# A change to a kernel

A Trainium2 kernel in raw Bass. Each change is traced through the code before it is run; then its result is given, and at the end why.

## The inputs

From the reference program:

~~~python
D_MODEL = 1024
BATCH = 1
SEQ = 512
DEPTH = 1
CHUNK = 64
N_META = 16
Q_BLOCK = 128
HEAD_DIM = 64
N_HEADS_FOX = 8
N_HEADS_SB = 8
WIDTH_FOX = N_HEADS_FOX * HEAD_DIM
WIDTH_SB = N_HEADS_SB * HEAD_DIM
D_FF = 2816
CONV_WIDTH = 3
EPS = 1e-6
SPLIT_SIZES = (WIDTH_FOX, WIDTH_FOX, WIDTH_FOX, N_HEADS_FOX,
               WIDTH_SB, WIDTH_SB, WIDTH_SB, D_MODEL, D_MODEL)
PROJ_WIDTH = sum(SPLIT_SIZES)
SPLIT_POINTS = tuple(sum(SPLIT_SIZES[:i + 1]) for i in range(len(SPLIT_SIZES) - 1))
PLE_DIM = 256
GLA_HEADS = 4
GLA_DK = 128
GLA_DV = 256
GLA_LOWRANK = 16
GLA_TAU = 16.0
GLA_CHUNK = 64
DSA_HEADS = 8
DSA_LATENT = 128
IDX_HEADS = 8
IDX_DIM = 64
TOPK_MAX = 256
REL_BUCKETS = 32
REL_MAX_DIST = 128
IN_SIZES = (
    GLA_HEADS * GLA_DK,
    GLA_HEADS * GLA_DK,
    GLA_HEADS * GLA_DV,
    GLA_HEADS * GLA_DV,
    GLA_LOWRANK,
    DSA_HEADS * DSA_LATENT,
    DSA_LATENT,
    IDX_HEADS * IDX_DIM,
    IDX_DIM,
    IDX_HEADS,
    2 * D_MODEL,
)
def setup_inputs(seed=0):
    out = dict(first_inputs(seed))
    for name, value in second_inputs(seed + 1).items():
        if name != "x":
            out[name + "_2"] = value
    return out
def setup_inputs(seed=0):
    import zlib
    import numpy as np
    out = dict(_drawn_inputs(seed))
    spreads = {}
    factors = {'conv_b': 3.174,
     'ffn1_norm_2': 4.269,
     'mix_norm_2': 2.676,
     'gla_alpha_b_2': 7.122,
     'gla_out_norm_2': 6.235,
     'ckv_norm_2': 8.0,
     'ffn2_norm_2': 5.075,
     'ple_norm_2': 8.0}
    for name, (base, spread) in spreads.items():
        noise = np.random.default_rng([zlib.crc32(name.encode()), seed]).standard_normal(out[name].shape)
        drawn = base * np.exp(spread * noise) if base else spread * noise
        out[name] = __import__('jax').numpy.asarray(drawn.astype(out[name].dtype))
    for name, factor in factors.items():
        out[name] = (out[name] * factor).astype(out[name].dtype)
    return out
~~~

## The kernel

This version passes the check below. Parts that the changes do not touch are left out, as marked.

~~~python
import math
from contextlib import ExitStack
import numpy as np
import concourse.bass as bass
from concourse import mybir
F32 = mybir.dt.float32
F32R = mybir.dt.float32r
I32 = mybir.dt.int32
ALU = mybir.AluOpType
ACT = mybir.ActivationFunctionType
AX = mybir.AxisListType
P = 128
D = 1024
KC = D // P
META = 16
SEQ = 512
T1 = SEQ + META
HALF = T1 // 2
BANK = 512
FF = 2816
FC = FF // P
# ... lines 22 to 29 left out
U_O = U_GATES + 8
U_WOUT = U_O + 4
U_UP = U_WOUT + 4
U_DOWN = U_UP + FC
U_END1 = U_DOWN + FC // 2
U_F1I = U_END1
U_F1O = U_F1I + FC
U_GQK = U_F1O + FC // 2
# ... lines 38 to 45 left out
U_DSAO = U_MG2 + 4
U_MIXO = U_DSAO + 4
U_F2I = U_MIXO + 4
# ... lines 49 to 52 left out
(G_PRE, G_MIX, G_FFN, G_POST, G_F1, G_MIX2, G_GLA, G_F2, G_PLE, G_FIN) = range(0, 80, 8)
# ... lines 54 to 58 left out
C_N = C_BF + 1
# ... lines 60 to 62 left out
    def up(self, ins):
        ins.then_inc(self.sem, 1)
        self.n += 1
        return self.n
    def wait(self, value=None):
        self.eng.wait_ge(self.sem, self.turn + (self.n if value is None else value))
    def enter(self, turns_done, per_turn):
        self.first, self.per = self.n, per_turn
# ... lines 71 to 77 left out
    both = [np.stack(cut[i:i + 2]) for i in range(0, len(cut), 2)]
# ... lines 79 to 135 left out
def build(nc, wstream, h0, fw, cvec, alpha_w, rel_bias, p2, ident_c, masks_c, gmask_c, onehot_c, out):
    n_units = wstream.shape[0]
    with ExitStack() as ctx:
        signals = {}
        def sig(name):
            if name not in signals:
                signals[name] = ctx.enter_context(nc.semaphore(name))
            return signals[name]
        place = {"at": 16512}
        def at(name, shape, dt=F32, offset=None):
            size = int(np.prod(shape[1:])) * 4
            if offset is None:
                offset = place["at"]
                place["at"] += (size + 31) // 32 * 32
            return nc.alloc_sbuf_tensor_at(name, list(shape), dt, offset=offset)
# ... lines 151 to 155 left out
        xhi = at("xhi", [P, KC, T1], F32R)
        xlo = at("xlo", [P, KC, T1], F32R)
        arena = place["at"]
# ... lines 159 to 162 left out
        cv = at("cv", [P, C_N])
# ... lines 164 to 167 left out
        temp = place["at"]
# ... lines 169 to 174 left out
        one_col = small[:, 0:1]
        neg_col = small[:, 1:2]
        eps_col = small[:, 2:3]
        ps = ctx.enter_context(nc.psum_tensor("ps", [P, 8 * BANK], F32))
        regions = ps[:].rearrange("p (r c) -> p r c", c=2 * BANK)
        LO = BANK - HALF
        def chunks1(b, n=2):
            return regions[:, 2 * b:2 * b + n, LO:LO + T1]
        def bank(i, n=1):
            return ps[:, i * BANK:(i + n) * BANK]
# ... lines 185 to 206 left out
        att = temp + 4 * T1 + 64
# ... lines 208 to 212 left out
        nident_r = at("nident_r", [P, P], F32R, offset=att + 16 * T1 + 5632)
        fox_p = [at(f"fox_p{i}", [P, T1], offset=gates_at + 4 * T1 * (11 + i)) for i in range(4)]
        assert 4 * T1 + 64 + 16 * T1 + 6144 <= room, room
# ... lines 216 to 221 stand in the diff
        mix = at("mix", [P, KC, SEQ], offset=x_at)
        x2hi = at("x2hi", [P, KC, SEQ], F32R, offset=x_at)
        x2lo = at("x2lo", [P, KC, SEQ], F32R, offset=x_at + 4 * KC * SEQ)
        sq = [at(f"sq{i}", [P, T1], offset=temp + 4 * T1 * i) for i in range(2)]
        nt = [at(f"nt{i}", [P, T1], offset=temp + 4 * T1 * (2 + i)) for i in range(3)]
        sq_sum = at("sq_sum", [P, T1], offset=temp + 4 * T1 * 8)
        root = [at(f"root{i}", [P, T1], offset=temp + 4 * T1 * (5 + i)) for i in range(3)]
        hhi = at("hhi", [P, FC, SEQ], F32R, offset=arena)
        hlo = at("hlo", [P, FC, SEQ], F32R, offset=arena + 4 * FC * SEQ)
# ... lines 231 to 236 stand in the diff
        outb = [at(f"outb{i}", [P, D], offset=arena + 4 * KC * SEQ + 4096 * i) for i in range(4)]
        assert room >= 19008, room
# ... lines 239 to 278 left out
        myh = at("myh", [P, 8, SEQ], F32R, offset=arena + 49152)
        myl = at("myl", [P, 8, SEQ], F32R, offset=arena + 65536)
        dt_ = [at(f"dt{i}", [P, 2, SEQ], offset=temp + 4096 * i) for i in range(2)]
# ... lines 282 to 300 left out
        SBI = [None]
# ... lines 302 to 337 left out
            return bank(4 + x)[:, 0:P * (FOX[n][1] + 1)]
        def fox_item(n, x):
# ... lines 340 to 345 stand in the diff
            return slice(64 * x, 64 * x + 64)
        def sb_width(n):
            return BANK if SBI[n] is not None else 5 * 64
        def stick_places(n, to):
# ... lines 350 to 356 left out
            every = to[:, c, 0:SEQ].rearrange("p (a b) -> p a b", b=2 * P)[:, :, 0:P]
# ... lines 358 to 368 left out
        def norm_places(n):
            T, at_ = NORMS[n]
            if T == T1:
                scale = regions[:, at_, LO:LO + T1]
                return scale, [slice(0, HALF), slice(HALF, T1)]
            return bank(at_), [slice(0, SEQ)]
# ... lines 375 to 383 stand in the diff
            sp.dma_start(cv[:], cvec).then_inc(sig("gains_in"), 16)
# ... lines 385 to 397 left out
        def _(pool):
# ... lines 399 to 413 left out
            with pool.Fori(1, n_units // 2) as i:
                for b in range(2):
# ... lines 416 to 418 left out
                    low_part(b, 3).then_inc(sig("lo_done"), 1)
# ... lines 420 to 426 stand in the diff
        def _(act):
# ... lines 428 to 434 left out
            def hi_of(u):
                if u < n_units:
                    weights_hi(u % 2, u // 2, u < 2)
            def rsqrt_of(total, share):
# ... lines 439 to 441 left out
                nc.scalar.activation(y, total, ACT.Ln, bias=eps_col, scale=share).then_inc(sig("log_done"), 1)
                act.wait_ge(sig("log_done"), n + 1)
                nc.scalar.activation(y, y, ACT.Exp, scale=-0.5).then_inc(sig("root_done"), 1)
# ... lines 445 to 478 stand in the diff
                rsqrt_of(norm_places(n)[0], 1.0 / D)
# ... lines 480 to 612 left out
            for m in range(8):
# ... lines 614 to 619 left out
                act.wait_ge(sig("y_sum"), m + 1)
# ... lines 621 to 629 stand in the diff
                act.wait_ge(sig("gate_ready"), i + (done + 1))
                if not first:
                    act.wait_ge(sig("prod"), i + done)
                return func(i)
            def conv_gate(i):
                nc.scalar.activation(gact[:], cg[:], ACT.Gelu_apprx_tanh).then_inc(sig("gate_act"), 1)
            def hidden_hi(i, unit0, done):
                b = (unit0 + 1) % 2
# ... lines 638 to 652 stand in the diff
                def silu(i):
                    nc.scalar.activation(gact[:], cg[:], ACT.Silu).then_inc(sig("gate_act"), 1)
                hi_of(unit0 + 2)
                hi_of(unit0 + 3)
                folded_root(n)
                act.wait_ge(sig("gate_ready"), done + 1)
                silu(0)
                act.wait_ge(sig("prod"), done + 1)
                nc.scalar.copy(hhi[:, 0:2, :], cvl[:]).then_inc(sig("hid_hi"), 1)
                with act.Fori(1, FC // 2) as i:
                    hidden_act(i, False, unit0, done, silu)
                    hidden_hi(i, unit0, done)
                for u in range(unit0 + FC, unit0 + FC + FC // 2 - 1):
                    hi_of(u + 2)
            swiglu(U_F1I, 1, 4)
            squares(hview, SEQ, lambda k: act.wait_ge(sig("down_evac"), KC + k + 1), U_GQK + 1)
            act.wait_ge(sig("unit_done"), U_GQK)
            act.dma_start(bucket[:], onehot_c).then_inc(sig("aux_in"), 16)
            act.dma_start(relb[:], rel_bias).then_inc(sig("aux_in"), 16)
# ... lines 672 to 678 stand in the diff
                    act.wait_ge(sig("evac2"), u - U_GQK)
            def side_out(u0, c, dst, src, func, scale=1.0):
# ... lines 681 to 787 left out
            for n in range(ND + 3):
# ... lines 789 to 801 left out
                if 0 <= m < ND:
# ... lines 803 to 816 stand in the diff
            raw_x(G_PLE, "down_evac", lambda k: 2 * KC + k + 1)
            hi_of(U_PLEG + 1)
# ... lines 819 to 828 left out
            nc.scalar.preload_act_table_set("natural_log_exp_and_others")
# ... lines 830 to 836 stand in the diff
                                     ).then_inc(sig("fin_ready"), 1)
            act.wait_ge(sig("total_done"), 9)
# ... lines 839 to 845 left out
        def _(dve):
# ... lines 847 to 849 left out
            def add_square(n, k):
# ... lines 851 to 857 stand in the diff
                n = roots[0]
# ... lines 859 to 873 left out
                step.wait()
                return y
            def norm():
# ... lines 877 to 896 stand in the diff
                return vec.tensor_tensor(dst, pair(src), scale, ALU.mult)
            def make_x(view, gain, T, base, xh=xhi, xl=xlo):
                scale = norm()
                for k in range(KC + 1):
                    if k < KC:
                        if k >= 3:
                            dve.wait_ge(sig("x_ready"), base + k - 2)
                        vec.scalar_tensor_tensor(out=nt[k % 3][:, 0:T], in0=view(k),
                                                 scalar=cv[:, gain + k:gain + k + 1], in1=scale,
                                                 op0=ALU.mult, op1=ALU.mult).then_inc(sig("nt_ready"), 1)
                    if k >= 1:
                        dve.wait_ge(sig("xhi_ready"), base + k)
                        vec.tensor_tensor(xl[:, k - 1, 0:T], nt[(k - 1) % 3][:, 0:T],
                                          xh[:, k - 1, 0:T].bitcast(F32), ALU.subtract
                                          ).then_inc(sig("x_ready"), 1)
            def add_normed(gain, T, first_token, base, mix, low=None):
                scale = norm()
                for k in range(KC + 1):
# ... lines 915 to 920 left out
                    if k >= 1:
                        step.wait(step.n - (1 if k < KC else 0))
                        hk = h[:, k - 1, first_token:first_token + T]
                        vec.tensor_tensor(hk, hk, nt[(k - 1) % 3][:, 0:T], ALU.add
                                          ).then_inc(sig("res_ready"), 1)
                    if low is not None and k >= 2:
# ... lines 927 to 933 stand in the diff
            dve.wait_ge(sig("gains_in"), 16)
            for k in range(KC):
                dve.wait_ge(sig("xhi_ready"), k + 1)
# ... lines 937 to 1086 left out
            for n in range(SB_STEPS):
# ... lines 1088 to 1100 left out
                if n < NS:
                    for x in range(2):
                        dve.wait_ge(sig("sb_l"), sb_item(n, x))
                        if n >= 1:
                            dve.wait_ge(sig("sb_acc"), sb_item(n - 1, x))
# ... lines 1106 to 1111 stand in the diff
            for m in range(8):
                if m % 2 == 0:
# ... lines 1114 to 1123 left out
                dve.wait_ge(sig("y_evac"), m + 1)
                vec.tensor_tensor(t0[:], t0[:], t1[:], ALU.add).then_inc(sig("y_sum"), 1)
# ... lines 1126 to 1146 stand in the diff
                            ins = vec.tensor_scalar(dst[:, c, :], src, wcol, bcol, ALU.mult, ALU.add)
                        else:
                            step.wait(step.n - 1)
                            ins = vec.scalar_tensor_tensor(out=dst[:, c, :], in0=src, scalar=wcol,
                                                           in1=dst[:, c, :], op0=ALU.mult, op1=ALU.add)
                        if tap == 2 and c == 1:
                            ins.then_inc(sig(done), 1)
                        else:
# ... lines 1155 to 1168 stand in the diff
                vec.tensor_tensor(cvl[:], cvl[:], gact[:], ALU.mult).then_inc(sig("prod"), 1)
                dve.wait_ge(sig("prod"), i + 1)
# ... lines 1171 to 1178 left out
            for m in range(KC):
                if m < KC - 1:
# ... lines 1181 to 1193 stand in the diff
                    gate, value = (2, 3) if first else (unit0 % 2, 1 - unit0 % 2)
                    dve.wait_ge(sig("unit_done"), i * 2 + (unit0 + 1))
# ... lines 1196 to 1203 left out
                    vec.tensor_tensor(cvl[:], cvl[:], gact[:], ALU.mult).then_inc(sig("prod"), 1)
# ... lines 1205 to 1367 left out
                vec.tensor_tensor(gc, gc, pair(bank(2 * (u % 2), 2)), ALU.mult).then_inc(sig("evac2"), 1)
# ... lines 1369 to 1437 left out
                vec.tensor_tensor(tc_[:], tc_[:], g1[:, 2 * c:2 * c + 2, :], ALU.add).then_inc(sig("my_ready"), 1)
# ... lines 1439 to 1441 left out
            for c in range(4):
                u = U_MIXO + c
                hc = h[:, 2 * c:2 * c + 2, META:T1]
                dve.wait_ge(sig("unit_done"), u + 1)
                vec.tensor_tensor(hc, hc, pair(bank(2 * (u % 2), 2)), ALU.add).then_inc(sig("evac2"), 1)
# ... lines 1447 to 1455 stand in the diff
                by_fold(sgp[:, 2 * i:2 * i + 2, :], bank(2 * (u % 2), 2)).then_inc(sig("pg_ready"), 1)
# ... lines 1457 to 1474 left out
        def _(pe):
            mm = nc.tensor.matmul
            norms = [1]
            def tile_products(slot, tile, places, xh, xl, first, last):
                cols = slice(tile * P, (tile + 1) * P)
                for p_, (w, xx) in enumerate(((whi, xh), (whi, xl), (wlo, xh))):
                    for dst, tok in places:
                        ins = mm(dst, w[slot][:, cols], xx(tok), start=first and p_ == 0, stop=last and p_ == 2,
                                 skip_group_check=True)
                return ins
            def places_of(b, c, T):
                if T == T1:
                    r = regions[:, 2 * b + c, :]
                    return [(r[:, LO:BANK], slice(0, HALF)), (r[:, BANK:BANK + HALF], slice(HALF, T1))]
                return [(bank(2 * b + c), slice(0, SEQ))]
            def unit(b, T, xh, xl, x_base=None, chunks=2, x_sig="x_ready", to=None):
                order = [(c, k) for c in range(chunks) for k in range(KC)]
                if x_base is not None:
                    order = [(c, k) for k in range(KC) for c in range(2)]
                for c, k in order:
                    if x_base is not None and c == 0:
                        pe.wait_ge(sig(x_sig), x_base + k + 1)
                    ins = tile_products(b, 2 * k + c, places_of(b if to is None else to, c, T),
                                        lambda tok: xh[:, k, tok], lambda tok: xl[:, k, tok],
                                        k == 0, k == KC - 1)
                ins.then_inc(sig("unit_done"), 1)
            def norm():
                n = norms[0]
# ... lines 1503 to 1513 stand in the diff
                    pe.wait_ge(sig("sq_done"), 8 * n + k + 1)
                    for tok in parts:
                        ins = mm(total[:, tok], one_col.to_broadcast([P, P]), sq[k % 2][:, tok],
                                 start=(k == 0), stop=(k == KC - 1))
                    ins.then_inc(sig("sq_used" if k < KC - 1 else "total_done"), 1)
            def wide_places(banks):
                r = regions[:, banks[0] // 2, :]
                return [(r[:, LO:BANK], slice(0, HALF)), (r[:, BANK:BANK + HALF], slice(HALF, T1))]
            def chunk_tile(u, c, k, banks):
                return tile_products(u % 2, 2 * k + c, wide_places(banks), lambda tok: xhi[:, k, tok],
                                     lambda tok: xlo[:, k, tok], k == 0, k == KC - 1)
            def v_tile(u0, j, k, banks):
                w = (u0 + k // 4) % 2
                cols, tok = slice((k % 4) * BANK, (k % 4 + 1) * BANK), v_tokens(j)
# ... lines 1528 to 1680 left out
            for n in range(SB_STEPS):
                if n < NS:
# ... lines 1683 to 1698 left out
                    else:
# ... lines 1700 to 1708 left out
                        for x in range(2):
                            for q, (head, i, _) in enumerate(SBI[n]):
                                col = 0 if q == 0 else BANK - P * (i + 1)
# ... lines 1712 to 1715 left out
                if m >= 0:
                    w, subs = sb_width(m), SBI[m] if SBI[m] is not None else [(0, 4, 0)]
                    tw = P if SBI[m] is not None else 64
                    for x in range(2):
                        pe.wait_ge(sig("sb_sp"), sb_item(m, x))
                        acc_, sp_ = bank(4 + 2 * (m % 2) + x), sb_p[x]
# ... lines 1722 to 1727 stand in the diff
                                         neg_col.to_broadcast([P, P]), later.to_broadcast([P, b, tw]), start=False,
                                         stop=False, skip_group_check=True)
# ... lines 1730 to 1766 left out
            for j in range(4):
                u = U_WOUT + j
                pe.wait_ge(sig("lo_done"), u + 1)
                if j >= 2:
                    pe.wait_ge(sig("mix_ready"), j - 1)
                else:
# ... lines 1773 to 1797 stand in the diff
                        pe.wait_ge(sig("lo_done"), unit0 + q + 1)
                    if k not in seen:
# ... lines 1800 to 1822 stand in the diff
                                                lambda tok: hid_row(hhi, row, tok), lambda tok: hid_row(hlo, row, tok),
                                                first and kk == 0, last and kk == 1)
# ... lines 1825 to 1836 left out
                for q in range(rest):
# ... lines 1838 to 1841 left out
                    two((unit0 + j) % 2, j, False, j == FC // 2 - 1).then_inc(sig("unit_done"), 1)
            def hid_row(t, row, tok):
# ... lines 1844 to 1852 stand in the diff
            pe.wait_ge(sig("down_evac"), KC)
            def swiglu(unit0, layer, order):
                done, b = layer * (FC // 2), unit0 % 2
                def units_of_pair(i, after):
                    pe.wait_ge(sig("lo_done"), i * 2 + (unit0 + 1))
                    if after:
                        pe.wait_ge(sig("gate_ready"), i + done)
                    unit(b, SEQ, x2hi, x2lo)
                    pe.wait_ge(sig("lo_done"), i * 2 + (unit0 + 2))
# ... lines 1862 to 1876 stand in the diff
                def one(b, i, wait_out, base=None):
                    pe.wait_ge(sig("lo_done"), i + (u0 + 1))
# ... lines 1879 to 2078 left out
            for k in range(KC):
                pe.wait_ge(sig("fin_ready"), k + 1)
                for j in range(2):
                    ins = turn(j, k)
# ... lines 2083 to 2089 stand in the diff
            ins.then_inc(sig("total_done"), 1)
            for j in (2, 3):
# ... lines 2092 to 2097 left out
def shape_constants():
    r, c = np.arange(P)[:, None], np.arange(P)[None, :]
    q = np.arange(META)[None, :]
    late = r - (P - META)
# ... lines 2102 to 2113 left out
    return np.eye(P, dtype=np.float32), masks.astype(np.float32), packed, onehot
# ... lines 2115 to 2126 left out
        args.append(nc.dram_tensor(name, a.shape, _mybir.dt.from_np(a.dtype), kind="ExternalInput").ap())
    for i, (shape, dtype) in enumerate(_OUTS):
# ... lines 2129 to 2133 left out
~~~

## The check

Each version is built for the chip and then run in the instruction-level simulator with its race detector on. The run must end, and the outputs must be finite and agree with the reference within bounds. A version can fail by a data race, a semaphore race, a deadlock, NaN or inf, wrong values, a read of memory that it has not written, or a refusal by the build. The simulator fills memory that was never written with NaN and refuses most reads of bytes that still belong to an earlier tile.

## Change 1, to the kernel above

~~~diff
--- before.py
+++ after.py
@@ -216,6 +216,7 @@
         sb_l = [at(f"sb_l{i}", [P, BANK], offset=att + 2048 * i) for i in range(2)]
         sb_p = [at(f"sb_p{i}", [P, BANK], offset=att + 4096 + 2048 * i) for i in range(2)]
         sb_a = [at(f"sb_a{i}", [P, BANK], offset=att + 16 * T1 + 2048 * i) for i in range(2)]
+        sb_s = [at(f"sb_s{i}", [P, 2 * P], offset=att + 16 * T1 + 6144 + 1024 * i) for i in range(2)]
         yhi, ylo = xhi, xlo
         mix1 = at("mix1", [P, KC, T1], offset=arena)
         yt = [at(f"yt{i}", [P, T1], offset=temp + 4 * T1 * i) for i in range(4)]
@@ -231,6 +232,10 @@
         cg = at("cg", [P, 2, SEQ], offset=temp)
         gact = at("gact", [P, 2, SEQ], offset=temp + 4096)
         cvl = at("cvl", [P, 2, SEQ], offset=temp + 8192)
+        up = at("up", [P, 2, T1], offset=temp + 12288)
+        fold1 = at("fold1", [P, T1], offset=temp + 16512)
+        first_up = at("first_up", [P, 4, T1], offset=arena + 4 * FC * SEQ + 24576)
+        sqa1 = at("sqa1", [P, KC, T1], offset=arena + 4 * FC * SEQ + 4096)
         fold = at("fold", [P, SEQ], offset=temp + 12672)
         sqa = at("sqa", [P, KC, SEQ], offset=arena + 24576)
         fin = at("fin", [P, KC, SEQ], offset=arena)
@@ -340,6 +345,10 @@
             return 2 * n + x if n else 1
         def sb_item(n, x):
             return 2 * n + x + 1
+        def has_sums(n):
+            return SBI[n] is not None and SBI[n][-1][1] >= 2
+        def sums_by(n, x):
+            return 2 * sum(1 for e in range(n) if has_sums(e)) + x + 1
         def o_bank(n):
             return bank(2 + n % 2)
         def rows_of(x):
@@ -375,9 +384,12 @@
         up0, f1, g2_, f2 = U_UP % 2, U_F1I % 2, U_GQK % 2, U_F2I % 2
         NORMS = [(T1, 2), (T1, 2 * up0), (T1, 2 * (1 - up0)), (SEQ, 2 * (1 - f1)), (SEQ, 2 * (1 - f1) + 1),
                  (SEQ, 2 * (1 - g2_)), (SEQ, 2 * (1 - f2) + 1), (SEQ, 6)]
-        BY_PE = [2]
-        BY_ADDING = [1, 3, 4, 5, 6, 7, 8]
-        FOLDED = [4, 6, 7]
+        LAST_BY_PE = [1, 3]
+        FOLDED = [2, 4, 6, 7]
+        def adds_before(n):
+            return sum(6 if e in LAST_BY_PE else 7 for e in range(1, n))
+        def hview(k):
+            return h[:, k, META:T1]
         block = ctx.enter_context(nc.Block())
         @block.sync
         def _(sp):
@@ -420,7 +432,7 @@
             for k in range(1, KC):
                 pool.wait_ge(sig("sq_done"), 8 * 8 + k + 1)
                 if k >= 2:
-                    pool.wait_ge(sig("sq_added"), 7 * BY_ADDING.index(8) + k - 1)
+                    pool.wait_ge(sig("sq_added"), adds_before(8) + k - 1)
                 nc.gpsimd.tensor_tensor(sq_sum[:, 0:SEQ], sq_sum[:, 0:SEQ], sq[k % 2][:, 0:SEQ], ALU.add
                                         ).then_inc(sig("sq_added"), 1)
         @block.scalar
@@ -445,34 +457,30 @@
             def squares(view, T, wait_source, late=None):
                 n = norms[0]
                 norms[0] += 1
-                if n != 2:
-                    nc.scalar.preload_act_table_set("natural_log_exp_and_others")
+                nc.scalar.preload_act_table_set("natural_log_exp_and_others")
                 for k in range(KC):
                     wait_source(k)
-                    dst = sq[k % 2]
-                    if n in BY_PE:
-                        if k >= 2:
-                            act.wait_ge(sig("sq_used"), 7 * BY_PE.index(n) + k - 1)
-                    elif k == 0:
-                        dst = sq_sum
-                    elif k >= 3:
-                        act.wait_ge(sig("sq_added"), 7 * BY_ADDING.index(n) + k - 2)
+                    dst = sq[k % 2] if k else sq_sum
+                    if k >= 3:
+                        act.wait_ge(sig("sq_added"), adds_before(n) + k - 2)
                     nc.scalar.activation(dst[:, 0:T], view(k), ACT.Square).then_inc(sig("sq_done"), 1)
-                if late is not None:
+                if late is not None and n not in LAST_BY_PE:
                     hi_of(late)
                 act.wait_ge(sig("total_done"), n + 1)
                 total, _ = norm_places(n)
                 rsqrt_of(total, 1.0 / D)
+                if late is not None and n in LAST_BY_PE:
+                    hi_of(late)
             def split_x(turn, x, T):
                 for k in range(KC):
                     act.wait_ge(sig("nt_ready"), turn * KC + k + 1)
                     nc.scalar.copy(x[:, k, 0:T], nt[k % 3][:, 0:T]).then_inc(sig("xhi_ready"), 1)
-            def raw_x(gain, source, before):
-                for k in range(KC):
+            def raw_x(gain, source, before, chunks=range(KC), view=hview, xh=x2hi, squared=sqa):
+                for k in chunks:
                     act.wait_ge(sig(source), before(k))
-                    nc.scalar.activation(x2hi[:, k, :], hview(k), ACT.Copy, scale=cv[:, gain + k:gain + k + 1]
-                                         ).then_inc(sig("xhi_ready"), 1)
-                    nc.scalar.activation(sqa[:, k, :], hview(k), ACT.Square).then_inc(sig("sq_done"), 1)
+                    nc.scalar.activation(xh[:, k, 0:view(k).shape[-1]], view(k), ACT.Copy,
+                                         scale=cv[:, gain + k:gain + k + 1]).then_inc(sig("xhi_ready"), 1)
+                    nc.scalar.activation(squared[:, k, :], view(k), ACT.Square).then_inc(sig("sq_done"), 1)
             def folded_root(n):
                 norms[0] += 1
                 act.wait_ge(sig("total_done"), n + 1)
@@ -621,9 +629,13 @@
                 nc.scalar.copy(yhi[:, m, :], yt[2 * (m % 2)][:]).then_inc(sig("y_hi"), 1)
             for u in range(U_WOUT, U_UP - 1):
                 hi_of(u + 2)
-            squares(lambda k: mix1[:, k, :], T1, lambda k: act.wait_ge(sig("mix_ready"), k // 2 + 1), U_UP + 1)
-            squares(lambda k: h[:, k, :], T1, lambda k: act.wait_ge(sig("res_ready"), k + 1))
-            split_x(0, xhi, T1)
+            def mixed(k):
+                if k < 7:
+                    act.wait_ge(sig("mix_ready"), k // 2 + 1)
+                else:
+                    act.wait_ge(sig("unit_done"), U_WOUT + 4)
+            squares(lambda k: mix1[:, k, :] if k < 7 else regions[:, 3, LO:LO + T1], T1, mixed, U_UP + 1)
+            raw_x(G_FFN, "res_ready", lambda k: k + 1, view=lambda k: h[:, k, :], xh=xhi, squared=sqa1)
             def hidden_act(i, first, unit0, done, func):
                 b = unit0 % 2
                 weights_hi(b, i + ((unit0 - b) // 2 + 1))
@@ -638,15 +650,24 @@
                 weights_hi(b, i + ((unit0 + 1 - b) // 2 + 1))
                 act.wait_ge(sig("prod"), i + (done + 1))
                 nc.scalar.copy(hhi[:, bass.ds(i * 2, 2), :], cvl[:]).then_inc(sig("hid_hi"), 1)
-            hidden_act(0, True, U_UP, 0, conv_gate)
-            hidden_hi(0, U_UP, 0)
+            hi_of(U_UP + 2)
+            hi_of(U_UP + 3)
+            folded_root(2)
+            act.wait_ge(sig("gate_ready"), 1)
+            conv_gate(0)
+            act.wait_ge(sig("prod"), 1)
+            nc.scalar.copy(hhi[:, 0:2, :], cvl[:]).then_inc(sig("hid_hi"), 1)
             with act.Fori(1, FC // 2) as i:
                 hidden_act(i, False, U_UP, 0, conv_gate)
                 hidden_hi(i, U_UP, 0)
             for u in range(U_DOWN, U_END1 - 1):
                 hi_of(u + 2)
-            squares(lambda k: mix[:, k, :], SEQ, lambda k: act.wait_ge(sig("down_evac"), k + 1), U_END1 + 1)
-            hview = lambda k: h[:, k, META:T1]
+            def put_down(k):
+                if k < 7:
+                    act.wait_ge(sig("down_evac"), k + 1)
+                else:
+                    act.wait_ge(sig("unit_done"), U_END1)
+            squares(lambda k: mix[:, k, :] if k < 7 else bank(7), SEQ, put_down, U_END1 + 1)
             raw_x(G_F1, "res_ready", lambda k: KC + k + 1)
             def swiglu(unit0, layer, n):
                 done = layer * (FC // 2)
@@ -672,7 +693,7 @@
             act.dma_start(aw[:], alpha_w).then_inc(sig("aux_in"), 16)
             act.dma_start(ga_m[:].bitcast(mybir.dt.int32), gmask_c[:, 0:P]).then_inc(sig("aux_in"), 16)
             act.dma_start(gb_m[:].bitcast(mybir.dt.int32), gmask_c[:, P:7 * P // 4]).then_inc(sig("aux_in"), 16)
-            split_x(1, x2hi, SEQ)
+            split_x(0, x2hi, SEQ)
             def in_order(u):
                 act.wait_ge(sig("unit_done"), u + 1)
                 if u > U_GQK:
@@ -803,14 +824,17 @@
                     j, hd = DI[m]
                     act.wait_ge(sig("da_o"), m + 1)
                     nc.scalar.copy(x2hi[:, hd, j * P:(j + 1) * P], bank(6 + m % 2)[:, 0:P]).then_inc(sig("da_hi"), 1)
-            for u in range(U_DSAO, U_F2I - 1):
+            for u in range(U_DSAO, U_MIXO):
                 hi_of(u + 2)
-                if u < U_MIXO:
-                    i = u - U_DSAO
-                    act.wait_ge(sig("my_ready"), i + 1)
-                    nc.scalar.copy(myh[:, 2 * i:2 * i + 2, :], dt_[i % 2][:]).then_inc(sig("my_hi"), 1)
+                i = u - U_DSAO
+                act.wait_ge(sig("my_ready"), i + 1)
+                nc.scalar.copy(myh[:, 2 * i:2 * i + 2, :], dt_[i % 2][:]).then_inc(sig("my_hi"), 1)
             nc.scalar.preload_act_table_set("natural_log_exp_and_others")
-            raw_x(G_F2, "evac2", lambda k: U_MIXO - U_GQK + k // 2 + 1)
+            for u in range(U_MIXO, U_F2I):
+                c = u - U_MIXO
+                if c < 3:
+                    hi_of(u + 2)
+                raw_x(G_F2, "evac2", lambda k: U_MIXO - U_GQK + k // 2 + 1, chunks=(2 * c, 2 * c + 1))
             hi_of(U_F2I + 1)
             swiglu(U_F2I, 2, 6)
             nc.scalar.preload_act_table_set("natural_log_exp_and_others")
@@ -830,7 +854,7 @@
             for k in range(KC):
                 act.wait_ge(sig("ple_added"), k + 1)
                 if k >= 3:
-                    act.wait_ge(sig("sq_added"), 7 * BY_ADDING.index(8) + k - 2)
+                    act.wait_ge(sig("sq_added"), adds_before(8) + k - 2)
                 nc.scalar.activation(sq[k % 2][:, 0:SEQ] if k else sq_sum[:, 0:SEQ], hview(k), ACT.Square
                                      ).then_inc(sig("sq_done"), 1)
                 nc.scalar.activation(fin[:, k, :], hview(k), ACT.Copy, scale=cv[:, G_FIN + k:G_FIN + k + 1]
@@ -851,7 +875,7 @@
                 T, _ = NORMS[n]
                 dve.wait_ge(sig("sq_done"), 8 * n + k + 1)
                 if k >= 2:
-                    dve.wait_ge(sig("sq_added"), 7 * BY_ADDING.index(n) + k - 1)
+                    dve.wait_ge(sig("sq_added"), adds_before(n) + k - 1)
                 vec.tensor_tensor(sq_sum[:, 0:T], sq_sum[:, 0:T], sq[k % 2][:, 0:T], ALU.add
                                   ).then_inc(sig("sq_added"), 1)
             def refined(total, share, done=None):
@@ -877,20 +901,23 @@
                 total, _ = norm_places(norms[0])
                 norms[0] += 1
                 return refined(total, 1.0 / D)
-            def raw_low(gain, k, base):
+            def raw_low(gain, k, base, view=hview, xh=x2hi, xl=x2lo):
+                T = view(k).shape[-1]
                 dve.wait_ge(sig("xhi_ready"), base + k + 1)
-                vec.scalar_tensor_tensor(out=x2lo[:, k, :], in0=hview(k), scalar=cv[:, gain + k:gain + k + 1],
-                                         in1=x2hi[:, k, :].bitcast(F32), op0=ALU.mult, op1=ALU.subtract
+                vec.scalar_tensor_tensor(out=xl[:, k, 0:T], in0=view(k), scalar=cv[:, gain + k:gain + k + 1],
+                                         in1=xh[:, k, 0:T].bitcast(F32), op0=ALU.mult, op1=ALU.subtract
                                          ).then_inc(sig("x_ready"), 1)
-            def folded_norm(n):
-                done = 7 * BY_ADDING.index(n)
+            def folded_sums(n, squared=sqa):
+                done = adds_before(n)
                 for k in range(1, KC):
                     dve.wait_ge(sig("sq_done"), 8 * n + k + 1)
                     if k >= 2:
                         dve.wait_ge(sig("sq_added"), done + k - 1)
-                    vec.tensor_tensor(sqa[:, 0, :], sqa[:, 0, :], sqa[:, k, :], ALU.add).then_inc(sig("sq_added"), 1)
+                    vec.tensor_tensor(squared[:, 0, :], squared[:, 0, :], squared[:, k, :], ALU.add
+                                      ).then_inc(sig("sq_added"), 1)
+            def folded_norm(n, to):
                 y = norm()
-                vec.tensor_copy(fold[:], y).then_inc(sig("fold_ready"), 1)
+                vec.tensor_copy(to[:], y).then_inc(sig("fold_ready"), 1)
                 dve.wait_ge(sig("fold_ready"), FOLDED.index(n) + 1)
             def by_fold(dst, src):
                 scale = fold[:].rearrange("p (a n) -> p a n", a=1).to_broadcast([P, 2, SEQ])
@@ -927,7 +954,6 @@
                         low(k - 2)
                 if low is not None:
                     low(KC - 1)
-            hview = lambda k: h[:, k, META:T1]
             step.up(vec.memset(small[:, 0:1], 1.0))
             step.up(vec.memset(small[:, 1:2], -1.0))
             vec.memset(small[:, 2:3], EPS).then_inc(sig("cols_ready"), 1)
@@ -1106,6 +1132,18 @@
                         vec.scalar_tensor_tensor(out=sb_p[x][:, 0:w], in0=bank(4 + 2 * (n % 2) + x)[:, 0:w], scalar=0.0,
                                                  in1=sb_l[x][:, 0:w], op0=ALU.max, op1=ALU.add
                                                  ).then_inc(sig("sb_sp"), 1)
+                    for x in range(2):
+                        if not has_sums(n):
+                            continue
+                        i, sp_, sum_ = SBI[n][-1][1], sb_p[x][:, BANK - P * (SBI[n][-1][1] + 1):], sb_s[x]
+                        dve.wait_ge(sig("sb_sp"), sb_item(n, x))
+                        ins = vec.tensor_tensor(sum_[:, (i - 2) * P:(i - 1) * P], sp_[:, (i - 1) * P:i * P],
+                                                sp_[:, i * P:(i + 1) * P], ALU.add)
+                        if i == 3:
+                            step.up(ins)
+                            step.wait()
+                            ins = vec.tensor_tensor(sum_[:, 0:P], sp_[:, P:2 * P], sum_[:, P:2 * P], ALU.add)
+                        ins.then_inc(sig("sb_sum"), 1)
             for d in outs_of(FOX_STEPS + SB_STEPS - 1):
                 dense_out(d)
             stick_lo(NS - 1)
@@ -1126,21 +1164,34 @@
                 dve.wait_ge(sig("y_hi"), m + 1)
                 vec.tensor_tensor(ylo[:, m, :], t0[:], yhi[:, m, :].bitcast(F32), ALU.subtract
                                   ).then_inc(sig("y_lo"), 1)
-            for j in range(4):
+            for j in range(3):
                 u = U_WOUT + j
                 dve.wait_ge(sig("unit_done"), u + 1)
                 vec.tensor_copy(mix1[:, 2 * j:2 * j + 2, :], chunks1(u % 2)).then_inc(sig("mix_ready"), 1)
-                for k in range(1, KC):
-                    if j == (2 if k < 6 else 3):
-                        add_square(1, k)
-            dve.wait_ge(sig("mix_ready"), 4)
-            add_normed(G_MIX, T1, 0, 0, mix1)
-            dve.wait_ge(sig("res_ready"), KC)
-            make_x(lambda k: h[:, k, :], G_FFN, T1, 8)
-            def conv(dst, b, i, col, done):
+            for k in range(1, 6):
+                add_square(1, k)
+            dve.wait_ge(sig("mix_half"), 1)
+            vec.tensor_copy(mix1[:, 6, :], regions[:, 2, LO:LO + T1]).then_inc(sig("mix_ready"), 1)
+            add_square(1, 6)
+            dve.wait_ge(sig("sq_done"), 16)
+            vec.tensor_copy(mix1[:, 7, :], regions[:, 3, LO:LO + T1]).then_inc(sig("mix_ready"), 1)
+            dve.wait_ge(sig("mix_ready"), 5)
+            whole = lambda k: h[:, k, :]
+            add_normed(G_MIX, T1, 0, 0, mix1, lambda k: raw_low(G_FFN, k, KC, whole, xhi, xlo))
+            folded_sums(2, sqa1)
+            for q in range(2):
+                dve.wait_ge(sig("unit_done"), U_UP + q + 1)
+                vec.tensor_copy(first_up[:, 2 * q:2 * q + 2, :], chunks1(q)).then_inc(sig("raw_out"), 1)
+            folded_norm(2, fold1)
+            every = fold1[:].rearrange("p (a n) -> p a n", a=1)
+            dve.wait_ge(sig("raw_out"), 2)
+            vec.tensor_tensor(first_up[:], first_up[:], every.to_broadcast([P, 4, T1]), ALU.mult
+                              ).then_inc(sig("raw_scaled"), 1)
+            dve.wait_ge(sig("raw_scaled"), 1)
+            def conv(dst, up, i, col, done):
                 for tap in range(3):
                     for c in range(2):
-                        src = regions[:, 2 * b + c, LO + META - 2 + tap:LO + META - 2 + tap + SEQ]
+                        src = up[:, c, META - 2 + tap:META - 2 + tap + SEQ]
                         wcol = cv[:, bass.ds(i * 2 + (C_CW + 2 * FC * tap + col + c), 1)]
                         if tap == 0:
                             bcol = cv[:, bass.ds(i * 2 + (C_CB + col + c), 1)]
@@ -1155,14 +1206,23 @@
                             step.up(ins)
             def hidden_conv(i, first):
                 b = U_UP % 2
-                dve.wait_ge(sig("unit_done"), i * 2 + (U_UP + 1))
+                used = slice(META - 2, T1)
+                scale = every[:, :, used].to_broadcast([P, 2, SEQ + 2])
                 if not first:
+                    dve.wait_ge(sig("unit_done"), i * 2 + (U_UP + 1))
+                    vec.tensor_tensor(up[:, :, used], chunks1(b)[:, :, used], scale, ALU.mult
+                                      ).then_inc(sig("up_gate"), 1)
+                    dve.wait_ge(sig("up_gate"), i)
                     dve.wait_ge(sig("gate_act"), i)
-                conv(cg, b, i, 0, "gate_ready")
-                dve.wait_ge(sig("unit_done"), i * 2 + (U_UP + 2))
+                conv(cg, first_up[:, 0:2] if first else up, i, 0, "gate_ready")
                 if not first:
+                    dve.wait_ge(sig("gate_ready"), i + 1)
+                    dve.wait_ge(sig("unit_done"), i * 2 + (U_UP + 2))
+                    vec.tensor_tensor(up[:, :, used], chunks1(1 - b)[:, :, used], scale, ALU.mult
+                                      ).then_inc(sig("up_value"), 1)
+                    dve.wait_ge(sig("up_value"), i)
                     dve.wait_ge(sig("hid_lo"), i)
-                conv(cvl, 1 - b, i, FC, "val_ready")
+                conv(cvl, first_up[:, 2:4] if first else up, i, FC, "val_ready")
                 dve.wait_ge(sig("val_ready"), i + 1)
                 step.wait()
                 dve.wait_ge(sig("gate_act"), i + 1)
@@ -1181,13 +1241,16 @@
                     dve.wait_ge(sig("down_done"), m + 1)
                 else:
                     dve.wait_ge(sig("unit_done"), U_END1)
+                if m == KC - 1:
+                    add_square(3, 6)
+                    dve.wait_ge(sig("sq_done"), 8 * 3 + KC)
                 vec.tensor_copy(mix[:, m, :], bank(m)).then_inc(sig("down_evac"), 1)
-                if m >= 2:
+                if 2 <= m < KC - 1:
                     add_square(3, m - 1)
-            add_square(3, KC - 1)
             dve.wait_ge(sig("down_evac"), KC)
             add_normed(G_POST, SEQ, META, KC, mix, lambda k: raw_low(G_F1, k, 2 * KC))
-            folded_norm(4)
+            folded_sums(4)
+            folded_norm(4, fold)
             def swiglu(unit0, layer):
                 done = layer * (FC // 2)
                 def one(i, first):
@@ -1447,9 +1510,11 @@
                 dve.wait_ge(sig("evac2"), u - U_GQK + 1)
                 for k in (2 * c, 2 * c + 1):
                     raw_low(G_F2, k, 4 * KC)
-            folded_norm(6)
+            folded_sums(6)
+            folded_norm(6, fold)
             swiglu(U_F2I, 2)
-            folded_norm(7)
+            folded_sums(7)
+            folded_norm(7, fold)
             for i in range(4):
                 u = U_PLEG + i
                 dve.wait_ge(sig("unit_done"), u + 1)
@@ -1503,11 +1568,16 @@
                 norms[0] += 1
                 T, _ = NORMS[n]
                 total, parts = norm_places(n)
-                if n in BY_ADDING:
-                    pe.wait_ge(sig("sq_added"), 7 * (BY_ADDING.index(n) + 1))
-                    src = sqa[:, 0, :] if n in FOLDED else sq_sum
+                pe.wait_ge(sig("sq_added"), adds_before(n + 1))
+                src = sq_sum if n not in FOLDED else sqa1[:, 0, :] if n == 2 else sqa[:, 0, :]
+                for tok in parts:
+                    ins = mm(total[:, tok], one_col.to_broadcast([P, P]), src[:, tok], start=True,
+                             stop=n not in LAST_BY_PE, skip_group_check=True)
+                if n in LAST_BY_PE:
+                    pe.wait_ge(sig("sq_done"), 8 * n + KC)
                     for tok in parts:
-                        ins = mm(total[:, tok], one_col.to_broadcast([P, P]), src[:, tok], start=True, stop=True)
+                        ins = mm(total[:, tok], one_col.to_broadcast([P, P]), sq[1][:, tok], start=False, stop=True,
+                                 skip_group_check=True)
                     ins.then_inc(sig("total_done"), 1)
                     return
                 for k in range(KC):
@@ -1722,6 +1792,14 @@
                         ins = mm(acc_[:, 0:w], ntri, sp_[:, 0:w], start=False, stop=False, skip_group_check=True)
                         for q, (head, i, _) in enumerate(subs):
                             col = 0 if q == 0 else BANK - P * (i + 1)
+                            if has_sums(m) and i >= 2:
+                                pe.wait_ge(sig("sb_sum"), sums_by(m, x))
+                                mm(acc_[:, col:col + (i - 1) * P], neg_col.to_broadcast([P, P]), sb_s[x][:, 0:(i - 1) * P],
+                                   start=False, stop=False, skip_group_check=True)
+                                ins = mm(acc_[:, col + (i - 1) * P:col + i * P], neg_col.to_broadcast([P, P]),
+                                         sp_[:, col + i * P:col + (i + 1) * P], start=False, stop=False,
+                                         skip_group_check=True)
+                                continue
                             for b in range(1, i + 1):
                                 later = sp_[:, col + b * tw:col + (b + 1) * tw].rearrange("p (a c) -> p a c", a=1)
                                 ins = mm(acc_[:, col:col + b * tw].rearrange("p (b c) -> p b c", c=tw),
@@ -1773,25 +1851,24 @@
                     pe.wait_ge(sig("y_evac"), 7 + j)
                 if j == 0:
                     unit(u % 2, T1, yhi, ylo, 0, x_sig="y_lo")
+                elif j < 3:
+                    unit(u % 2, T1, yhi, ylo)
                 else:
-                    unit(u % 2, T1, yhi, ylo)
+                    for c in range(2):
+                        for k in range(KC):
+                            ins = tile_products(u % 2, 2 * k + c, places_of(u % 2, c, T1), lambda tok: yhi[:, k, tok],
+                                                lambda tok: ylo[:, k, tok], k == 0, k == KC - 1)
+                        ins.then_inc(sig("unit_done" if c else "mix_half"), 1)
             pe.wait_ge(sig("mix_ready"), 3)
             norm()
-            pe.wait_ge(sig("mix_ready"), 4)
-            norm()
-            def up_pair(i, unit0, T, done, first=False, x_base=None):
-                b = unit0 % 2
-                pe.wait_ge(sig("lo_done"), i * 2 + (unit0 + 1))
-                if not first:
-                    pe.wait_ge(sig("gate_ready"), i + done)
-                unit(b, T, xhi, xlo, x_base)
-                pe.wait_ge(sig("lo_done"), i * 2 + (unit0 + 2))
-                if not first:
-                    pe.wait_ge(sig("val_ready"), i + done)
-                else:
-                    pe.wait_ge(sig("x_ready"), x_base + KC)
-                unit(1 - b, T, xhi, xlo)
-            def raw_pair(unit0, x_base, order):
+            pe.wait_ge(sig("mix_ready"), 5)
+            def up_unit(i, q, waits):
+                b = q
+                pe.wait_ge(sig("lo_done"), i * 2 + (U_UP + q + 1))
+                if waits:
+                    pe.wait_ge(sig("up_value" if q else "up_gate"), i - 1)
+                unit(b, T1, xhi, xlo)
+            def raw_pair(unit0, x_base, order, T, xh, xl, to):
                 b, seen = unit0 % 2, set()
                 for q, k in order:
                     if ("unit", q) not in seen:
@@ -1800,23 +1877,22 @@
                         pe.wait_ge(sig("x_ready"), x_base + k + 1)
                     seen |= {("unit", q), k}
                     for c in range(2):
-                        ins = tile_products((b + q) % 2, 2 * k + c, places_of(2 + q, c, SEQ), lambda tok: x2hi[:, k, tok],
-                                            lambda tok: x2lo[:, k, tok], k == 0, k == KC - 1)
+                        ins = tile_products((b + q) % 2, 2 * k + c, places_of(to + q, c, T), lambda tok: xh[:, k, tok],
+                                            lambda tok: xl[:, k, tok], k == 0, k == KC - 1)
                     if k == KC - 1:
                         ins.then_inc(sig("unit_done"), 1)
             def down(unit0, layer):
                 pairs, up_b = (layer + 1) * (FC // 2), (unit0 - FC) % 2
                 if layer == 0:
-                    free = [(range(4 * up_b, 4 * up_b + 4), "gate_ready"),
-                            (range(4 - 4 * up_b, 8 - 4 * up_b), "val_ready")]
+                    free = [(range(0, 4), "up_gate", pairs - 1), (range(4, 8), "up_value", pairs - 1)]
                 else:
-                    free = [(range(4, 8), "hid_hi"), (range(2 * up_b, 2 * up_b + 2), "gate_ready"),
-                            (range(2 - 2 * up_b, 4 - 2 * up_b), "val_ready")]
-                all_free = [(range(KC), None)]
+                    free = [(range(4, 8), "hid_hi", pairs - 1), (range(2 * up_b, 2 * up_b + 2), "gate_ready", pairs),
+                            (range(2 - 2 * up_b, 4 - 2 * up_b), "val_ready", pairs)]
+                all_free = [(range(KC), None, 0)]
                 def two(b, j, first, last):
-                    for m, freed in [(m, f) for banks, f in (free if first else all_free) for m in banks]:
+                    for m, freed, count in [(m, f, e) for banks, f, e in (free if first else all_free) for m in banks]:
                         if freed is not None:
-                            pe.wait_ge(sig(freed), pairs - (1 if freed == "hid_hi" else 0))
+                            pe.wait_ge(sig(freed), count)
                         for kk in range(2):
                             row = j * 2 + kk
                             ins = tile_products(b, kk * KC + m, [(bank(m), slice(0, SEQ))],
@@ -1844,9 +1920,23 @@
                 if isinstance(row, int):
                     return t[:, row, tok]
                 return t[:, bass.ds(row, 1), tok].rearrange("p a n -> p (a n)")
-            up_pair(0, U_UP, T1, 0, True, 8)
-            with pe.Fori(1, FC // 2) as i:
-                up_pair(i, U_UP, T1, 0)
+            both = [(q, k) for k in range(4) for q in range(2)] + [(q, k) for q in range(2) for k in range(4, KC)]
+            raw_pair(U_UP, KC, both, T1, xhi, xlo, 0)
+            pe.wait_ge(sig("lo_done"), U_UP + 3)
+            pe.wait_ge(sig("raw_out"), 1)
+            for c in range(2):
+                if c == 1:
+                    pe.wait_ge(sig("raw_out"), 2)
+                    norm()
+                for k in range(KC):
+                    ins = tile_products(0, 2 * k + c, places_of(0, c, T1), lambda tok: xhi[:, k, tok],
+                                        lambda tok: xlo[:, k, tok], k == 0, k == KC - 1)
+            ins.then_inc(sig("unit_done"), 1)
+            pe.wait_ge(sig("fold_ready"), 1)
+            up_unit(1, 1, False)
+            with pe.Fori(2, FC // 2) as i:
+                for q in range(2):
+                    up_unit(i, q, True)
             down(U_DOWN, 0)
             pe.wait_ge(sig("down_evac"), 4)
             norm()
@@ -1862,15 +1952,15 @@
                     if after:
                         pe.wait_ge(sig("val_ready"), i + done)
                     else:
-                        pe.wait_ge(sig("fold_ready"), layer)
+                        pe.wait_ge(sig("fold_ready"), layer + 1)
                     unit(1 - b, SEQ, x2hi, x2lo)
-                raw_pair(unit0, 2 * KC * layer, order)
+                raw_pair(unit0, 2 * KC * layer, order, SEQ, x2hi, x2lo, 2)
                 norm()
                 units_of_pair(1, False)
                 with pe.Fori(2, FC // 2) as i:
                     units_of_pair(i, True)
                 down(unit0 + FC, layer)
-            swiglu(U_F1I, 1, [(q, k) for k in range(4) for q in range(2)] + [(q, k) for q in range(2) for k in range(4, KC)])
+            swiglu(U_F1I, 1, both)
             pe.wait_ge(sig("down_evac"), KC + 4)
             norm()
             def units(u0, n, xh, xl, x_base=None, x_sig="x_ready"):
@@ -2083,7 +2173,7 @@
                     if k == KC - 1:
                         ins.then_inc(sig("out_turned"), 1)
             pe.wait_ge(sig("ple_added"), KC)
-            pe.wait_ge(sig("sq_added"), 7 * len(BY_ADDING))
+            pe.wait_ge(sig("sq_added"), adds_before(9))
             for j in range(4):
                 ins = mm(bank(4)[:, j:j + 1], sq_sum[:, j * P:(j + 1) * P], one_col, start=(j == 0), stop=(j == 3),
                          skip_group_check=True)
~~~

### Trace

1. The hunks in diff order.
   - New `sb_s` pair at `att + 16*T1 + 6144`.
   - New `up`, `fold1`, `first_up` and `sqa1`.
   - `has_sums`/`sums_by` index the semaphore `sb_sum`.
   - `LAST_BY_PE = [1, 3]`, `FOLDED = [2, 4, 6, 7]`, `adds_before`; `hview` moves up.
   - The Pool wait uses `adds_before(8)`.
   - ACT `squares` and `raw_x` are rewritten; norm 2 becomes raw and folded, norms 1 and 3 read their last chunk from PSUM.
   - The first up pair is unrolled, and `split_x(1, ...)` becomes `split_x(0, ...)`.
   - The MIXO loop is interleaved with `raw_x` chunks.
   - DVE: `raw_low`, `folded_sums`/`folded_norm`, the `sb_s` sums, evacuation of mix1, `first_up`, scaled convolution, and a late `mix` 7.
   - PE: `norm()` rewritten; suffix sums through `sb_s`; wout 3 split with `mix_half`; `raw_pair`, `up_unit`, new `down` thresholds, `fold_ready` by `layer + 1`.

2. Space. `T1` = 528, so a T1 row is 2112 bytes. `att` = temp+2176. `sb_s` starts at temp+2176+8448+6144 = temp+16768 and ends at temp+18816. `up` is 12288..16512 and `fold1` is 16512..18624. The assertion `room >= 19008` covers all three. `sqa1` is arena+49152..66048 and `first_up` is arena+69632..78080, both inside `hlo` (45056..90112). Pair 0 of `hlo` writes 45056..49152, which stops exactly at `sqa1`. Rows 12 to 16 of `hlo`, which lie over `first_up`, are written from pair 6 on, after its convolution reads.

3. Does `fold1` collide with `root`? `root[2]` is 14784..16896, so they share 384 bytes. The lines of `refined` that choose `y` are left out. The old `fold` at 12672 lay on `root[1]`. This stays open and is not used as a finding.

4. Adding counts. `adds_before(1)` = 0, (2) = 6, (3) = 13, (4) = 19, (5) = 26, (9) = 54. DVE gives norm 1 six adds (k = 1..5, then 6), norm 2 seven in `folded_sums(2, sqa1)`, and norm 3 six (k = 1..5 at m = 2..6, then `add_square(3, 6)`). They agree.

5. Norm 1 end. `mix_ready` counts 1, 2, 3 for units, 4 for chunk 6, 5 for chunk 7. ACT k = 6 waits 6//2+1 = 4; k = 7 waits `unit_done` U_WOUT+4 and reads `regions[:, 3]`. DVE reads the same region only after `sq_done` 16, so the two readers of that bank do not meet. ACT reads region 3 only after DVE's copy of region 2 has raised `mix_ready` to 4. PE waits for `mix_ready` 3 before norm 1. No cycle: `mix_half` comes from PE before unit 3 ends.

6. PE `norm()` itself. The changed body is
   `pe.wait_ge(sig("sq_added"), adds_before(n + 1))`, then a matmul of `src` with `stop=n not in LAST_BY_PE`, then
   `if n in LAST_BY_PE:` with the wait, the `sq[1]` matmul, `ins.then_inc(sig("total_done"), 1)` and `return`.
   The increment and the `return` are context lines at the deeper indentation, so they belong to the `if`. What happens for n = 2? Control continues into the unremoved `for k in range(KC):`, whose lines are
   `pe.wait_ge(sig("sq_done"), 8 * n + k + 1)` and
   `ins = mm(total[:, tok], one_col..., sq[k % 2][:, tok], start=(k == 0), stop=(k == KC - 1))`.

7. Norm 2 by hand. The first matmul writes the right sum from `sqa1[:, 0, :]` and stops, without an increment. The loop waits for `sq_done` 17..24, which ACT supplies. k = 0 has `start=True`, so the correct total is overwritten. k = 0..7 add `sq[0]` and `sq[1]` four times each. ACT wrote the squares of norm 2 into `sqa1`, so `sq[0]` and `sq[1]` still hold norm 1's chunks 6 and 7. At k = 7 `total_done` goes up by one, to the value ACT waits for, so nothing hangs. `sq_used` rises and no printed line waits on it any longer. The total is positive, finite and wrong.

8. Norms 1 and 3 take the `return`. Norm 4 repeats norm 2's fault with norm 3's stale squares. Norm 5 uses `sq_sum`, but its total becomes four times chunks 6 and 7: positive and wrong.

9. Is the stale data always squares? `sq` lies at temp+0..4224. Before norm 6, `dt_[0]` at temp..4096 received signed mixer values. Before norm 7, layer 2's `swiglu` used `cg` at temp..4096 and `gact` at temp+4096. `cg` holds the signed gate values before Silu. For norm 7, `sq[0][:, 0:512]` is `cg` row 0 and `sq[1][:, 0:512]` is `cg` row 1 from element 16 plus a few of `gact`. The total is a signed sum over 128 partitions, for 512 tokens, so some columns are negative.

10. What follows a negative total? ACT runs `activation(y, total, ACT.Ln, bias=eps_col, scale=share)` and then `Exp` with -0.5. `EPS` is 1e-6 and does not lift a sum of ordinary size. The logarithm of a negative number is NaN; the Trainium skill does not give a finite result for it. On a chip, NaN passes through `Exp` and the refinement into `fold`, then into products added to `h`.

11. Could a race come first? The loop's reads of `sq` follow the earlier writers: `cg` through `gate_ready`, which `down` waits for, `gact` through `prod` and `hid_hi`, and `dt_` through `my_hi`. Later writers come after `total_done`. Both groups in the total bank are issued by PE in order, and the Trainium skill's page "PSUM — Partial Sum Buffer" says matmul writes land in issue order. No race is seen there.

12. Remaining places. `sb_s` is rewritten after the DVE wait on `sb_acc` of item n-1, and PE waits `sums_by`; i = 3 gives sums 2+3 in slot 1 and 1+2+3 in slot 0, with block 3 used directly, which is algebraically right. The PE pair loop from i = 2 waits `up_gate`/`up_value` i-1, matching DVE's increments from i = 1; `down` waits pairs-1 = 10, also consistent. `fold_ready` 1, 2, 3 match FOLDED. The up-unit for pair 1's gate waits `raw_out` 1 and 2 for its banks.

13. Weighing. The fall-through in `norm()` happens on every schedule for n = 2, 4, 5, 6, 7. Norms 2, 4 and 5 give finite wrong sums, and the signed leftovers under norms 6 and 7 should send negative arguments to `Ln`. The forecast is NaN on the way and in the output; finite wrong values is the next most likely report.

Verdict before the run: it produces NaN or inf (chance of passing: 3 in 100).

### Result

The version read memory that it had not written, or went out of bounds.

~~~text
RuntimeError: Attempt to read data for sbuf tensor sq0_117 (id: 74) accessed memory that's potentially conflicting with
  - dt0_197 (line 150, 
~~~

## Trying a fix

Step 6 found the fall-through in PE `norm()`, and step 9 the overlay: sq0_117 is `sq[0]`, read for a folded norm while its bytes belong to dt0_197, `dt_[0]`. The message is cut after "line 150". The repair must signal `total_done` for every norm and drop the loop.

~~~diff
--- before.py
+++ after.py
@@ -1579,12 +1579,5 @@
                         ins = mm(total[:, tok], one_col.to_broadcast([P, P]), sq[1][:, tok], start=False, stop=True,
                                  skip_group_check=True)
-                    ins.then_inc(sig("total_done"), 1)
-                    return
-                for k in range(KC):
-                    pe.wait_ge(sig("sq_done"), 8 * n + k + 1)
-                    for tok in parts:
-                        ins = mm(total[:, tok], one_col.to_broadcast([P, P]), sq[k % 2][:, tok],
-                                 start=(k == 0), stop=(k == KC - 1))
-                    ins.then_inc(sig("sq_used" if k < KC - 1 else "total_done"), 1)
+                ins.then_inc(sig("total_done"), 1)
             def wide_places(banks):
                 r = regions[:, banks[0] // 2, :]
~~~

Each PE norm now issues its sum once and raises `total_done` once; only norms 1 and 3 read `sq[1]`. Norms 2, 4, 6 and 7 keep the folded total, so the stale read of `sq[0]` disappears. The semaphore count stays one per norm. The remaining risk is a fault hidden behind the stopped run, above all the 384 bytes shared by `fold1` and `root[2]`, or a race around the unrolled first up pair. A pass is more likely than not. Chance of passing: 84 in 100.

The patched version passed the check.

The two runs differ only in the loop and in where `total_done` is raised, so the pass bears out the fall-through as the fault; nothing was run on a chip. The patch cures the fault: the total made from the added squares now stands. It gives up no part of the change and adds no wait. Moving the increment and the `return` one level out, and so leaving the loop unreachable, would mend it equally.

## Why change 1 failed

The deciding rule, that most reads of bytes last written under another tensor are refused, comes from the check. Before the change `if n in BY_ADDING:` returned for every norm but 2, and `squares` wrote all eight chunks of norm 2 into `sq` for the loop. A chip would be harmed: the k = 0 matmul has `start=True` and overwrites the right total (the code, and the Trainium skill's page "PSUM — Partial Sum Buffer" on `first_mm`).

The trace in hindsight. The forecast was wrong about the report, though the fault was found. Step 6 decided it. Step 9 even placed `dt_[0]` over `sq` before norm 6, but took the bytes for usable numbers. Step 13 is false: "The forecast is NaN on the way and in the output". The run stopped at the refused read, likely in norm 6, before norm 7's signed `cg` values could matter. Its "finite wrong values is the next most likely report" fails for the same reason. Step 3 rested on left-out lines of `refined`; the patched version keeps the range that `fold1` shares with `root[2]`, and the check does not object. Step 12 is wrong in saying that pair 1's gate unit waits for `raw_out` 1 and 2 "for its banks": its banks are regions 0 and 1, which `raw_out` 1 frees, while `raw_out` 2 follows the copy of `chunks1(1)` and guards the region of norm 2's total. This does not touch the result.

To carry over. When a helper's general path is rewritten above an old loop, check which cases still fall into the loop, and for each buffer it reads ask which tensor name last wrote those bytes; in the check, a refused read stops the run before the values it would have returned can have any effect.
